# A change to a kernel

A Trainium2 kernel in Tile for eight cores. Each change is traced through the code before it is run; then its result is given, and at the end why.

## The inputs

From the reference program:

~~~python
D_MODEL = 1024
BATCH = 1
SEQ = 2048
DEPTH = 1
CHUNK = 64
Q_BLOCK = 128
EPS = 1e-6
D_MIX = D_MODEL
M_HEADS = 4
M_WIDTH = D_MIX // 2
M_HEAD_DIM = M_WIDTH // M_HEADS
CONV_WIDTH = 4
A_HEADS = 4
A_WIDTH = D_MIX - M_WIDTH
A_HEAD_DIM = A_WIDTH // A_HEADS
A_QK_DIM = A_HEAD_DIM // 2
IN_SIZES = (2 * M_WIDTH, M_WIDTH, M_WIDTH, M_HEADS, M_HEADS, A_WIDTH, A_WIDTH, A_WIDTH)
IN_COLS = sum(IN_SIZES)
IN_SPLITS = tuple(int(s) for s in np.cumsum(IN_SIZES)[:-1])
N_GROUPS = 4
EXPERTS_PER_GROUP = 8
N_EXPERTS = N_GROUPS * EXPERTS_PER_GROUP
TOP_K = 2
D_EXPERT = D_MODEL // 2
MOE_BLOCK = 256
kernel_name = 'hymba_mlstm_diffattn_hmoe_block'
_drawn_inputs = setup_float32
def setup_float32(seed: int = 0) -> dict:
    key = jax.random.key(0)
    ks = jax.random.split(key, 24)
    nrm = jax.random.normal
    f32 = jnp.float32
    L = DEPTH
    gain = lambda k, n: 1.0 + 0.01 * nrm(k, (L, n), f32)
    return {
        'x': nrm(ks[0], (BATCH, SEQ, D_MODEL), f32),
        'norm1_w': gain(ks[1], D_MODEL),
        'w_in': nrm(ks[2], (L, D_MODEL, IN_COLS), f32) * D_MODEL ** -0.5,
        'b_igate': 0.1 * nrm(ks[3], (L, M_HEADS), f32),
        'b_fgate': jnp.linspace(3.0, 6.0, M_HEADS, dtype=f32)[None, :] + 0.1 * nrm(ks[4], (L, M_HEADS), f32),
        'conv_w': nrm(ks[5], (L, CONV_WIDTH, 2 * M_WIDTH), f32) * CONV_WIDTH ** -0.5,
        'conv_b': 0.01 * nrm(ks[6], (L, 2 * M_WIDTH), f32),
        'm_norm_w': gain(ks[7], M_HEAD_DIM),
        'q_norm_w': gain(ks[8], A_QK_DIM),
        'k_norm_w': gain(ks[9], A_QK_DIM),
        'lambda_q1': 0.1 * nrm(ks[10], (L, A_QK_DIM), f32),
        'lambda_k1': 0.1 * nrm(ks[11], (L, A_QK_DIM), f32),
        'lambda_q2': 0.1 * nrm(ks[12], (L, A_QK_DIM), f32),
        'lambda_k2': 0.1 * nrm(ks[13], (L, A_QK_DIM), f32),
        'a_norm_w': gain(ks[14], A_HEAD_DIM),
        'w_out': nrm(ks[15], (L, D_MIX, D_MODEL), f32) * D_MIX ** -0.5,
        'norm2_w': gain(ks[16], D_MODEL),
        'w_group': nrm(ks[17], (L, D_MODEL, N_GROUPS), f32) * D_MODEL ** -0.5,
        'b_group': 0.01 * nrm(ks[18], (L, N_GROUPS), f32),
        'w_expert': nrm(ks[19], (L, D_MODEL, N_EXPERTS), f32) * D_MODEL ** -0.5,
        'b_expert': 0.01 * nrm(ks[20], (L, N_EXPERTS), f32),
        'w_gate': nrm(ks[21], (L, N_EXPERTS, D_MODEL, D_EXPERT), f32) * D_MODEL ** -0.5,
        'w_up': nrm(ks[22], (L, N_EXPERTS, D_MODEL, D_EXPERT), f32) * D_MODEL ** -0.5,
        'w_down': nrm(ks[23], (L, N_EXPERTS, D_EXPERT, D_MODEL), f32) * D_EXPERT ** -0.5,
    }
def setup_float32(seed=0):
    import zlib
    import numpy as np
    out = dict(_drawn_inputs(seed))
    spreads = {}
    factors = {'b_igate': 64.0,
     'conv_b': 4.506,
     'm_norm_w': 3.869,
     'q_norm_w': 5.106,
     'k_norm_w': 4.231,
     'lambda_q1': 5.857,
     'a_norm_w': 4.498,
     'norm2_w': 3.208,
     'b_group': 5.835,
     'b_expert': 4.807}
    for name, (base, spread) in spreads.items():
        noise = np.random.default_rng([zlib.crc32(name.encode()), seed]).standard_normal(out[name].shape)
        drawn = base * np.exp(spread * noise) if base else spread * noise
        out[name] = __import__('jax').numpy.asarray(drawn.astype(out[name].dtype))
    for name, factor in factors.items():
        out[name] = (out[name] * factor).astype(out[name].dtype)
    return out
def setup_inputs():
    return {k: jnp.asarray(v).astype(jnp.bfloat16) for k, v in setup_float32(0).items()}
~~~

## The kernel

This version passes the check below. Parts that the changes do not touch are left out, as marked.

~~~python
import math
from contextlib import ExitStack
import concourse.bass as bass
from concourse import mybir
A = mybir.AluOpType
AF = mybir.ActivationFunctionType
AX = mybir.AxisListType
F32 = mybir.dt.float32
BF = mybir.dt.bfloat16
F16 = mybir.dt.float16
I32 = mybir.dt.int32
U32 = mybir.dt.uint32
GROUPS = [list(range(8))]
# ... lines 14 to 19 stand in the diff
def kernel(tc, ins, outs):
    nc = tc.nc
    V, S, G, T = nc.vector, nc.scalar, nc.gpsimd, nc.tensor
    dma = nc.sync.dma_start
    out = outs[0]
    pid = nc.partition_id()
    head = pid // 2
    def dump(name, ap, shape, dt=F32):
        if DBG:
            d = nc.dram_tensor("dbg_" + name, list(shape), dt, kind="Internal")
            dma(out=d[tuple(slice(None) for _ in shape)], in_=ap)
    xall = [nc.dram_tensor(f"xall{a}", [1024, 1024], BF, kind="Internal") for a in range(2)]
    pc = [nc.dram_tensor(f"pc{a}", [1024, 1024], BF, kind="Internal") for a in range(2)]
    es = ExitStack()
    with es:
        per = es.enter_context(tc.sbuf_pool(name="per", bufs=1))
        ps = es.enter_context(tc.psum_pool(name="ps", bufs=2))
        sm = es.enter_context(tc.sbuf_pool(name="sm", bufs=2))
        def pst(tag, shape, dt=F32):
            return ps.tile(shape, dt, name="ps_" + tag, tag=tag)
        identf = per.tile([128, 128], F32, name="identf")
        G.memset(identf[:], 0.0)
        G.affine_select(out=identf[:], in_=identf[:], compare_op=A.not_equal, fill=1.0, base=0, pattern=[[-1, 128]], channel_multiplier=1)
        identb = per.tile([128, 128], BF, name="identb")
        V.tensor_copy(identb[:], identf[:])
        identh = per.tile([128, 128], F16, name="identh")
        V.tensor_copy(identh[:], identf[:])
# ... lines 47 to 51 left out
        G.affine_select(out=us[:], in_=onesf[:], compare_op=A.is_gt, fill=0.0, base=0, pattern=[[1, 128]], channel_multiplier=-1)
        cmask = per.tile([128, 4, 128], BF, name="cmask")
        G.memset(cmask[:], 0.0)
        G.affine_select(out=cmask[:], in_=cmask[:], compare_op=A.is_ge, fill=NEG, base=0, pattern=[[0, 4], [1, 128]], channel_multiplier=-1)
# ... lines 56 to 62 left out
        G.iota(iota8[:], pattern=[[1, 8]], base=0, channel_multiplier=0, allow_small_or_imprecise_dtypes=True)
        zer16 = per.tile([128, 128], F32, name="zer16")
        V.memset(zer16[:], 0.0)
        pidf = per.tile([128, 1], F32, name="pidf")
        V.tensor_copy(pidf[:], iota8[:, bass.ds(pid, 1)])
        i88 = per.tile([128, 4], F32, name="i88")
        V.tensor_scalar(out=i88[:], in0=iota8[:, 0:4], scalar1=8.0, scalar2=None, op0=A.mult)
        pg4 = per.tile([128, 4], F32, name="pg4")
        V.tensor_scalar(out=pg4[:], in0=i88[:], scalar1=pidf[:], scalar2=None, op0=A.add)
        usm1 = per.tile([128, 128], F16, name="usm1")
        V.tensor_scalar(out=usm1[:], in0=us[:], scalar1=-1.0, scalar2=None, op0=A.add)
        def rsqrt_into(outt, x, scale, eps, n):
            t = sm.tile([128, 16], F32, name="rst", tag="rst")
            V.tensor_scalar(out=t[:, 0:n], in0=x, scalar1=scale, scalar2=eps, op0=A.mult, op1=A.add)
            G.tensor_tensor(out=outt, in0=t[:, 0:n], in1=mhalf[:, 0:n], op=A.pow)
        def run(*gens):
            for g in gens:
                for _ in g:
                    pass
        def step(g, n=1):
            for _ in range(n):
                next(g, None)
        ENG = {mybir.EngineType.PE, mybir.EngineType.DVE, mybir.EngineType.Activation, mybir.EngineType.Pool}
# ... lines 86 to 91 left out
        V.tensor_copy(oh16[:], identf[0:16, 0:16].unsqueeze(2).to_broadcast([16, 16, 128]))
        x = ins["x"][0]
        xts = []
        def load_x(i):
            t = pb2.tile([128, 1024], BF, name="xin", tag="xin", bufs=6)
            dma(out=t[:], in_=x[i * 128:(i + 1) * 128, :])
            xts.append(t)
        load_x(0)
        vr = per.tile([28, 128], BF, name="vr")
        dma(out=vr[0:8, :], in_=ins["norm1_w"][0].rearrange("(k p) -> k p", p=128))
        wv = ins["w_in"][0].rearrange("(k p) n -> p k n", p=128)
        wA = pP.tile([128, 8, 386], BF, name="wA")
        wG = pP.tile([128, 8, 8], BF, name="wG")
        wB = pP.tile([128, 8, 256], BF, name="wB")
        dma(out=wA[:, :, 0:64], in_=wv[:, :, bass.ds(pid * 64 + 2056, 64)])
        dma(out=wA[:, :, 64:128], in_=wv[:, :, bass.ds(pid * 64 + 2568, 64)])
        dma(out=wG[:], in_=wv[:, :, 2048:2056])
        dma(out=wA[:, :, 130:258], in_=wv[:, :, bass.ds(head * 128 + 3080, 128)])
        dma(out=wA[:, :, 258:322], in_=wv[:, :, bass.ds(pid * 64 + 1024, 64)])
        dma(out=wA[:, :, 322:386], in_=wv[:, :, bass.ds(pid * 64 + 1536, 64)])
        for i in range(1, 4):
            load_x(i)
        dma(out=wB[:, :, 0:128], in_=wv[:, :, bass.ds(head * 128, 128)])
        dma(out=wB[:, :, 128:256], in_=wv[:, :, bass.ds(head * 128 + 512, 128)])
        bqk = pP.tile([128, 2, 64], BF, name="bqk")
        dma(out=bqk[:, 0, :], in_=ins["q_norm_w"][0].partition_broadcast(128))
        dma(out=bqk[:, 1, :], in_=ins["k_norm_w"][0].partition_broadcast(128))
        dma(out=vr[16:20, :], in_=ins["conv_w"][0][:, bass.ds(head * 128, 128)])
        dma(out=vr[20:24, :], in_=ins["conv_w"][0][:, bass.ds(head * 128 + 512, 128)])
        dma(out=vr[24:25, :], in_=ins["conv_b"][:, bass.ds(head * 128, 128)])
        dma(out=vr[25:26, :], in_=ins["conv_b"][:, bass.ds(head * 128 + 512, 128)])
        dma(out=vr[8:16, :], in_=ins["norm2_w"][0].rearrange("(k p) -> k p", p=128))
        dma(out=vr[26:27, :], in_=ins["m_norm_w"][:, :])
        dma(out=vr[27:28, :], in_=ins["a_norm_w"][:, :])
        for i in range(4, 16):
            load_x(i)
        bgt = per.tile([128, 2, 4], BF, name="bgt")
        dma(out=bgt[:, 0, :], in_=ins["b_igate"][0].partition_broadcast(128))
        dma(out=bgt[:, 1, :], in_=ins["b_fgate"][0].partition_broadcast(128))
        lamv = pP.tile([128, 4, 64], BF, name="lamv")
        for k, nme in enumerate(["lambda_q1", "lambda_k1", "lambda_q2", "lambda_k2"]):
            dma(out=lamv[:, k, :], in_=ins[nme][0].partition_broadcast(128))
        brb = per.tile([128, 36], BF, name="brb")
        dma(out=brb[:, 0:4], in_=ins["b_group"][0].partition_broadcast(128))
        dma(out=brb[:, 4:36], in_=ins["b_expert"][0].partition_broadcast(128))
        w2b = per.tile([128, 1024], BF, name="w2b")
        dma(out=w2b[:], in_=ins["norm2_w"][0].partition_broadcast(128))
        wrb = per.tile([128, 8, 36], BF, name="wrb")
        dma(out=wrb[:, :, 0:4], in_=ins["w_group"][0].rearrange("(k p) n -> p k n", p=128))
        dma(out=wrb[:, :, 4:36], in_=ins["w_expert"][0].rearrange("(k p) n -> p k n", p=128))
        xo = per.tile([128, 2, 1024], BF, name="xo")
        for a in range(2):
            dma(out=xo[:, a, :], in_=x[bass.ds(pid * 128 + a * 1024, 128), :])
        eg, eu, ed = {}, {}, {}
        def load_expert(pool, g, which="gu", gate=False):
            for nme, key, dct in (("g", "w_gate", eg), ("u", "w_up", eu)):
                if nme in which:
                    t = pool.tile([128, 8, 512], BF, name=f"e{nme}{g}")
                    if gate:
                        G.tensor_copy(t[0:1, 0, 0:1], rcv[1][0:1, 0, 0:1])
                    dma(out=t[:], in_=ins[key][0][bass.ds(pid + 8 * g, 1)].rearrange("e (k p) f -> p (e k) f", p=128))
                    dct[g] = t
        def load_down(pool, g):
            td = pool.tile([128, 4, 1024], BF, name=f"ed{g}")
            dma(out=td[:], in_=ins["w_down"][0][bass.ds(pid + 8 * g, 1)].rearrange("e (k p) f -> p (e k) f", p=128))
            ed[g] = td
        x1 = [per.tile([128, 1024], F32, name=f"x1{a}") for a in range(2)]
        zt = x1[0][:, 0:512].bitcast(BF)
        V.memset(x1[0][:, 0:512], 0.0)
        vc = per.tile([128, 28], F32, name="vc")
        pv = pst("tp", [128, 28], BF)
        T.transpose(pv[:, 0:8], vr[0:8, :], identb[0:8, 0:8])
        V.tensor_copy(vc[:, 0:8], pv[:, 0:8])
        w1s = per.tile([128, 8], F32, name="w1s")
        V.tensor_scalar(out=w1s[:], in0=vc[:, 0:8], scalar1=32.0, scalar2=None, op0=A.mult)
# ... lines 167 to 176 left out
        def small_vectors():
            pv = pst("tp", [128, 28], BF)
            T.transpose(pv[:, 0:28], vr[0:28, :], identb[0:28, 0:28])
# ... lines 180 to 185 left out
            V.tensor_reduce(out=lsum[:], in_=lp[:], axis=AX.X, op=A.add)
            S.activation(out=lexp[:], in_=lsum[:], func=AF.Exp)
            V.scalar_tensor_tensor(out=neglam[:], in0=lexp[:, 1:2], scalar=-(0.8 - 0.6), in1=lexp[:, 0:1], op0=A.add, op1=A.subtract)
            V.tensor_copy(gb[:].unsqueeze(2), bgt[:, :, bass.ds(head, 1)])
            V.tensor_copy(brt[:], brb[:])
            for kt in range(8):
                G.tensor_scalar(out=wr[:, kt, :], in0=wrb[:, kt, :], scalar1=vc[:, 8 + kt:9 + kt], scalar2=None, op0=A.mult)
        oh8 = pP.tile([8, 4, 128], F16, name="oh8")
        oh8s = pP.tile([8, 4], F32, name="oh8s")
        V.tensor_reduce(out=oh8s[:], in_=identf[0:8, 0:8].rearrange("p (j h) -> p j h", h=2), axis=AX.X, op=A.add)
        V.tensor_copy(oh8[:], oh8s[:].unsqueeze(2).to_broadcast([8, 4, 128]))
# ... lines 197 to 199 left out
        mm = pB.tile([128, 16, 2, 65], F16, name="mm")
# ... lines 201 to 207 left out
        def stage_x(g):
            xTg = pb2.tile([128, 8, 512], BF, name="xT", tag="xT")
            xT.append(xTg)
            for j in range(4):
                i = 4 * g + j
                pt = pst("tp", [128, 8, 128], BF)
                for kt in range(8):
                    T.transpose(pt[:, kt, :], xts[i][:, kt * 128:(kt + 1) * 128], identb[:])
                (V.tensor_copy if j % 2 == 0 else S.copy)(xTg[:, :, j * 128:(j + 1) * 128], pt[:])
                junk = pb2.tile([128, 1024], BF, name="junk", tag="junk")
                S.activation(out=junk[:], in_=xts[i][:], func=AF.Square, accum_out=ss[:, i:i + 1])
# ... lines 219 to 221 left out
            G.tensor_tensor(out=rs[:, 4 * g:4 * g + 4], in0=t4[:], in1=mhalf[:, 0:4], op=A.pow)
            rhl = pb2.tile([128, 4, 2], F16, name="rhl", tag="rhl")
            V.tensor_copy(rhl[:, :, 0], rs[:, 4 * g:4 * g + 4])
            V.tensor_tensor(out=rhl[:, :, 1], in0=rs[:, 4 * g:4 * g + 4], in1=rhl[:, :, 0], op=A.subtract)
            rbs[g] = rhl
        def stage_proj(g):
# ... lines 228 to 230 left out
            for j in range(4):
                i = 4 * g + j
                pa = pst("mm", [128, 386])
# ... lines 234 to 240 left out
                S.copy(qk[:, j, :], pa[:, 0:130])
                V.tensor_scalar(out=vx[:, i, 0:128], in0=pa[:, 130:258], scalar1=rs[:, i:i + 1], scalar2=None, op0=A.mult)
                V.tensor_scalar(out=mm[:, i, :, 0:64], in0=pa[:, 258:386].rearrange("p (a f) -> p a f", a=2), scalar1=rs[:, i:i + 1], scalar2=None, op0=A.mult)
            V.tensor_tensor(out=gt[:, 4 * g:4 * g + 4, :], in0=qk[:, :, 128:130], in1=rs[:, 4 * g:4 * g + 4].unsqueeze(2).to_broadcast([128, 4, 2]), op=A.mult)
        def stage_qk(g):
# ... lines 246 to 275 left out
            pt = pst("tp", [128, 2, 512], F16)
# ... lines 277 to 281 left out
            pt = pst("tp", [128, 512], F16)
# ... lines 283 to 313 left out
        def attn_max(g, tag="mm"):
# ... lines 315 to 325 left out
            pt = pst("tp", [128, 512], F16)
# ... lines 327 to 372 left out
        for kt in range(8):
            V.tensor_scalar(out=whi[:, kt, :], in0=wA[:, kt, :], scalar1=w1s[:, kt:kt + 1], scalar2=None, op0=A.mult)
            V.scalar_tensor_tensor(out=wlo[:, kt, :], in0=wA[:, kt, 0:130], scalar=w1s[:, kt:kt + 1], in1=whi[:, kt, 0:130], op0=A.mult, op1=A.subtract)
        for kt in range(8):
# ... lines 377 to 400 left out
        V.scalar_tensor_tensor(out=fab[:], in0=gif[:, 1, :], scalar=-1.0, in1=gif[:, 1, :], op0=A.mult, op1=A.min)
        fe = pB.tile([128, 16], F32, name="fe")
        S.activation(out=fe[:], in_=fab[:], func=AF.Exp)
        fl = pB.tile([128, 16], F32, name="fl")
        S.activation(out=fl[:], in_=fe[:], func=AF.Ln, bias=1.0)
        V.scalar_tensor_tensor(out=gif[:, 1, :], in0=gif[:, 1, :], scalar=0.0, in1=fl[:], op0=A.min, op1=A.subtract)
# ... lines 407 to 413 left out
        V.tensor_tensor_scan(out=bi[:], data0=gr[:, 1, :], data1=zer16[0:16, :], initial=0.0, op0=A.add, op1=A.add)
# ... lines 415 to 418 left out
        V.tensor_scalar(out=R3[:, 2, :], in0=bi[:], scalar1=off[:], scalar2=None, op0=A.add)
        V.tensor_tensor(out=R3[:, 0, :], in0=gr[:, 0, :], in1=R3[:, 2, :], op=A.subtract)
        cm = pB.tile([16, 128], F32, name="cm")
        V.tensor_tensor_scan(out=cm[:], data0=R3[:, 0, :], data1=R3[:, 0, :], initial=0.0, op0=A.max, op1=A.max)
# ... lines 423 to 428 left out
        V.tensor_tensor_scan(out=mrw[:, 1:17], data0=trow[:], data1=trow[:], initial=0.0, op0=A.max, op1=A.max)
# ... lines 430 to 433 left out
        V.tensor_scalar(out=R3[:, 1, :], in0=cm[:], scalar1=mpc[:], scalar2=None, op0=A.max)
        nml = pB.tile([16, 2, 128], F16, name="nml")
        V.tensor_scalar(out=nml[:, 0, :], in0=R3[:, 1, :], scalar1=-1.0, scalar2=None, op0=A.mult)
        V.scalar_tensor_tensor(out=nml[:, 1, :], in0=R3[:, 1, :], scalar=-1.0, in1=nml[:, 0, :], op0=A.mult, op1=A.subtract)
# ... lines 438 to 448 left out
        V.tensor_scalar(out=ab[:], in0=tok[:, 0, :], scalar1=LSC, scalar2=None, op0=A.add)
        ge = pB.tile([128, 4, 16], F32, name="ge")
        V.tensor_tensor(out=ge[:, 0, :], in0=tok[:, 0, :], in1=mbc[:, 1:17], op=A.subtract)
        V.scalar_tensor_tensor(out=ge[:, 1, :], in0=mbc[:, 0:16], scalar=LSC, in1=tok[:, 1, :], op0=A.add, op1=A.subtract)
        V.tensor_tensor(out=ge[:, 2, :], in0=mbc[:, 0:16], in1=mbc[:, 1:17], op=A.subtract)
        V.scalar_tensor_tensor(out=ge[:, 3, :], in0=tok[:, 2, :], scalar=-1.0, in1=tok[:, 1, :], op0=A.mult, op1=A.subtract)
        V.tensor_scalar(out=ge[:, 3, :], in0=ge[:, 3, :], scalar1=85.0, scalar2=None, op0=A.min)
        gx = pB.tile([128, 4, 16], F32, name="gx")
        S.activation(out=gx[:], in_=ge[:], func=AF.Exp)
# ... lines 458 to 469 left out
        for a in range(2):
            for k in range(8):
                dma(out=pc[a][k * 128:(k + 1) * 128, :], in_=zt)
        pM = es.enter_context(tc.sbuf_pool(name="pM", bufs=1))
        pd2 = es.enter_context(tc.sbuf_pool(name="pd2", bufs=2))
        esC = ExitStack()
        pC = esC.enter_context(tc.sbuf_pool(name="pC", bufs=2))
        wo = pC.tile([128, 8, 1024], BF, name="wo", bufs=1)
        dma(out=wo[:], in_=ins["w_out"][0].rearrange("(k p) n -> p k n", p=128))
        attn(0)
        Chs = []
        def mlstm(g):
            pk = pst("tp", [128, 4, 128], F16)
# ... lines 483 to 486 left out
            S.copy(ktok[:], pk[:])
            wvt = pb2.tile([128, 4, 65], F16, name="wvt", tag="wvt")
            V.tensor_tensor(out=wvt[:], in0=mm[:, 4 * g:4 * g + 4, 0, :], in1=gx[:, 0, 4 * g:4 * g + 4].unsqueeze(2).to_broadcast([128, 4, 65]), op=A.mult)
            pu = pst("mm", [128, 4, 65])
            for j in range(4):
                T.matmul(pu[:, j, :], lhsT=ktok[:, j, :], rhs=wvt[:, j, :], start=True, stop=True)
            for j in range(4):
# ... lines 494 to 500 left out
                S.copy(Ch[:], C[:])
                Chs.append((Ch, C))
            pd = pst("s", [128, 4, 128])
            T.matmul(pd[:].rearrange("p a b -> p (a b)"), lhsT=identb[:], rhs=cmask[:].rearrange("p a b -> p (a b)"), start=True, stop=False, skip_group_check=True)
# ... lines 505 to 508 left out
            for j in range(4):
                S.activation(out=D[:, j, :], in_=pd[:, j, :], func=AF.Exp, bias=ab[:, 4 * g + j:4 * g + j + 1])
            pS = pst("s", [128, 4, 128])
# ... lines 512 to 516 left out
            pn = pst("mm", [128, 4, 65])
            for j in range(4):
                T.matmul(pn[:, j, :], lhsT=Pm[:, j, :], rhs=mm[:, 4 * g + j, 0, :], start=True, stop=True)
            nt = pb2.tile([128, 4, 65], F32, name="nt", tag="nt", bufs=1)
            pi = pst("s", [128, 4, 65])
# ... lines 522 to 529 left out
            V.tensor_tensor(out=ni[:, j0:4, :], in0=pi[:, j0:4, :], in1=gx[:, 1, 4 * g + j0:4 * g + 4].unsqueeze(2).to_broadcast([128, n, 65]), op=A.mult)
# ... lines 531 to 538 left out
            S.activation(out=tg_[:], in_=mm[:, 4 * g:4 * g + 4, 1, 0:64], func=AF.Tanh, scale=0.5)
            hh = pb2.tile([128, 4, 64], F32, name="hh", tag="hh", bufs=1)
            V.tensor_tensor(out=hh[:], in0=nt[:, :, 0:64], in1=rc[:].unsqueeze(2).to_broadcast([128, 4, 64]), op=A.mult)
# ... lines 542 to 546 left out
        h2 = [per.tile([128, 1024], BF, name=f"h2{a}") for a in range(2)]
        rt = [per.tile([128, 8], F32, name=f"rt{a}") for a in range(2)]
        rall = per.tile([128, 2, 8, 8], F32, name="rall")
# ... lines 550 to 553 left out
        def exchange_in(a):
            with tc.collective(replica_groups=GROUPS, shared_outs=[rcv[a][:]], sems=1) as cc:
                inc = cc.remote_dma_broadcast_einops(rcv[a][:], snd[a][:], remote_sem=cc.sems[0], rearrange="R p S f -> S p R f")
                cc.wait_inc(cc.sems[0], inc, acquire=[rcv[a][:]])
        cst = {}
        def c1(a):
            rv = rcv[a][:].rearrange("p (h c) f -> p h c f", c=2)
            of = pC.tile([128, 4, 128], F32, name="of", tag="of", bufs=1)
            sqa = pC.tile([128, 2, 512], F32, name="sqa", tag="c4", bufs=1)
            s8 = pC.tile([128, 8], F32, name="s8c", tag="s8")
            S.activation(out=sqa[:, 0].rearrange("p (h c f) -> p h c f", h=4, c=2), in_=rv[:, :, :, 128:192], func=AF.Square)
            V.scalar_tensor_tensor(out=of[:], in0=rv[:, :, 1, 0:128], scalar=neglam[:], in1=rv[:, :, 0, 0:128], op0=A.mult, op1=A.add)
            S.activation(out=sqa[:, 1].rearrange("p (h f) -> p h f", h=4), in_=of[:], func=AF.Square)
            for k in range(2):
                V.tensor_reduce(out=s8[:, 4 * k:4 * k + 4], in_=sqa[:, k].rearrange("p (h f) -> p h f", h=4), axis=AX.X, op=A.add)
            rn = pC.tile([128, 8], F32, name="rnc", tag="rn")
            rsqrt_into(rn[:], s8[:], 1.0 / 128, EPS, 8)
            yield
            hc = pC.tile([128, 1024], F16, name="hc", tag="hc", bufs=1)
            V.tensor_tensor(out=hc[:, 0:512].rearrange("p (h c f) -> p h c f", h=4, c=2), in0=rv[:, :, :, 128:192],
                            in1=rn[:, 0:4].unsqueeze(2).unsqueeze(3).to_broadcast([128, 4, 2, 64]), op=A.mult)
            V.tensor_tensor(out=hc[:, 512:1024].rearrange("p (h f) -> p h f", h=4), in0=of[:],
                            in1=rn[:, 4:8].unsqueeze(2).to_broadcast([128, 4, 128]), op=A.mult)
            cst[a] = hc
        def c23(a):
            hc = cst[a]
            pt = pst("tp", [128, 8, 128], F16)
            for kt in range(8):
                T.transpose(pt[:, kt, :], hc[:, kt * 128:(kt + 1) * 128], identh[:])
            hT = pC.tile([128, 8, 128], F16, name="hT", tag="hT", bufs=1)
            S.activation(out=hT[:, 0:4, :], in_=pt[:, 0:4, :], func=AF.Copy, scale=vc[:, 26:27])
            V.tensor_scalar(out=hT[:, 4:8, :], in0=pt[:, 4:8, :], scalar1=wan[:], scalar2=None, op0=A.mult)
            yield
# ... lines 587 to 589 left out
            def x1t(hf):
                pt = pst("s", [128, 4, 128])
                for k in range(4):
                    kt = hf * 4 + k
                    T.transpose(pt[:, k, :], x1[a][:, kt * 128:(kt + 1) * 128], identf[:])
                S.copy(x1T[:, hf * 4:hf * 4 + 4, :], pt[:])
            for n in range(2):
                px = pst("mm", [128, 512])
# ... lines 598 to 601 left out
                S.activation(out=junk[:, ns], in_=x1[a][:, ns], func=AF.Square, accum_out=s2[:, n:n + 1])
                if n == 0:
                    yield
            x1t(0)
            yield
# ... lines 607 to 616 left out
            yield
            pl = pst("mm", [128, 36])
# ... lines 619 to 631 left out
            S.activation(out=ee[:], in_=gp[:, 0:4], func=AF.Exp, bias=nm[:], accum_out=sg[:])
# ... lines 633 to 635 left out
            V.tensor_scalar(out=ohg[:], in0=i88[:], scalar1=g8[:], scalar2=None, op0=A.is_equal)
            el = pC.tile([128, 4, 8], F32, name="el", tag="el")
            V.tensor_tensor(out=el[:], in0=lg[:].rearrange("p (g e) -> p g e", g=4), in1=ohg[:].unsqueeze(2).to_broadcast([128, 4, 8]), op=A.mult)
            e8 = pC.tile([128, 8], F32, name="e8", tag="e8")
            V.tensor_reduce(out=e8[:], in_=el[:].rearrange("p g e -> p e g"), axis=AX.X, op=A.add)
# ... lines 641 to 643 left out
            V.tensor_tensor(out=dd[:], in0=t8[:, 1:2], in1=t8[:, 0:1], op=A.subtract)
            S.activation(out=dd[:], in_=dd[:], func=AF.Exp)
            j8 = pC.tile([128, 8], U32, name="j8", tag="j8")
            V.max_index(out=j8[:], in_max=t8[:], in_values=e8[:])
            V.tensor_scalar(out=rt[a][:, 0:2], in0=j8[:, 0:2], scalar1=g8[:], scalar2=None, op0=A.add)
            dv = pC.tile([128, 1], F32, name="dv", tag="dv")
            V.scalar_tensor_tensor(out=dv[:], in0=dd[:], scalar=1.0, in1=sg[:], op0=A.add, op1=A.mult)
            V.reciprocal(rt[a][:, 2:3], dv[:])
            V.tensor_tensor(out=rt[a][:, 3:4], in0=rt[a][:, 2:3], in1=dd[:], op=A.mult)
            exchange_rt(a)
            exchange_h2(a, 1)
        def exchange_h2(a, n):
            ns = slice(n * 512, (n + 1) * 512)
            xo_v = xall[a][:, ns].rearrange("(r p) d -> p r d", r=8)
            with tc.collective(replica_groups=GROUPS, shared_outs=[xall[a][:, ns]], sems=1) as cc:
                inc = cc.remote_dma_broadcast_einops(xo_v, h2[a][:, ns], remote_sem=cc.sems[0], repeat="R p d -> S p R d")
                cc.wait_inc(cc.sems[0], inc, acquire=[xall[a][:, ns]])
        def exchange_rt(a):
            with tc.collective(replica_groups=GROUPS, shared_outs=[rall[:, a]], sems=1, stream="rt") as cc:
                inc = cc.remote_dma_broadcast_einops(rall[:, a], rt[a][:], remote_sem=cc.sems[0], repeat="R p e -> S p R e")
                cc.wait_inc(cc.sems[0], inc, acquire=[rall[:, a]])
        iot = pM.tile([128, 4 * CAP], F16, name="iot")
        G.iota(iot[:], pattern=[[301, 4], [1, CAP]], base=1, channel_multiplier=0, allow_small_or_imprecise_dtypes=True)
        goff = pM.tile([128, 4], F32, name="goff")
        G.iota(goff[:], pattern=[[301, 4]], base=1, channel_multiplier=0, allow_small_or_imprecise_dtypes=True)
        rstm = pM.tile([128, 4, 8], F32, name="rstm")
        V.memset(rstm[:], 1.0)
        V.memset(rstm[:, :, 0:1], 0.0)
# ... lines 672 to 687 stand in the diff
        disp = {}
        def dispatch_tiles(a):
            mt = lambda name, shape, dt=F32: pM.tile(shape, dt, name=f"{name}{a}")
            disp[a] = dict(xg=[pd2.tile([128, 1024], BF, name="xg", tag="xg", bufs=4) for _ in range(4)], sidx=mt("sidx", [128, 4], I32),
                           wsl=mt("wsl", [128, 4]), cb=mt("cb", [128, 5]), nxi=mt("nxi", [128, 1], I32), osl=mt("osl", [128, 8]))
        def dispatch(a, tag):
            o = disp[a]
            mt = lambda name, shape, dt=F32: pM.tile(shape, dt, name=name, tag=name, bufs=1)
            ra = rall[:, a]
            va = val[:, a]
            eq = mt("eq", [128, 2, 4, 8])
            V.tensor_tensor(out=eq[:], in0=ra[:, :, 0:2].rearrange("p t k -> p k t").unsqueeze(2).to_broadcast([128, 2, 4, 8]),
                            in1=pg4[:].unsqueeze(1).unsqueeze(3).to_broadcast([128, 2, 4, 8]), op=A.is_equal)
            mk = mt("mk", [128, 4, 8], F16)
            V.tensor_tensor(out=mk[:], in0=eq[:, 0], in1=eq[:, 1], op=A.add)
            incl = mt("incl", [128, 4, 8], F16)
            mkf = mk[:].rearrange("p g t -> p (g t)")
            V.tensor_tensor_scan(out=incl[:].rearrange("p g t -> p (g t)"), data0=rstm[:].rearrange("p g t -> p (g t)"), data1=mkf, initial=0.0, op0=A.mult, op1=A.add)
            pcu = pst(tag, [128, 4, 9])
            T.matmul(pcu[:, :, 0:8], lhsT=onesh[:], rhs=incl[:], start=True, stop=False, skip_group_check=True)
            T.matmul(pcu[:, :, 0:8], lhsT=usm1[:], rhs=mk[:], start=False, stop=True, skip_group_check=True)
            T.matmul(pcu[:, :, 8:9], lhsT=onesh[:], rhs=incl[:, :, 7:8], start=False, stop=True, skip_group_check=True)
            eqw = mt("eqw", [128, 2, 4, 8])
            V.tensor_tensor(out=eqw[:], in0=ra[:, :, 2:4].rearrange("p t k -> p k t").unsqueeze(2).to_broadcast([128, 2, 4, 8]), in1=eq[:], op=A.mult)
            ws = mt("ws", [128, 8])
            V.tensor_reduce(out=ws[:], in_=eqw[:].rearrange("p k g t -> p t (k g)"), axis=AX.X, op=A.add)
            V.tensor_scalar(out=va[:, :, 1], in0=ws[:], scalar1=0.5, scalar2=None, op0=A.mult)
            V.scalar_tensor_tensor(out=va[:, :, 2], in0=ws[:], scalar=0.5, in1=va[:, :, 1], op0=A.mult, op1=A.subtract)
            yield
            key = mt("key", [128, 4, 8])
            V.scalar_tensor_tensor(out=key[:], in0=pcu[:, :, 0:8], scalar=300.0, in1=goff[:].unsqueeze(2).to_broadcast([128, 4, 8]), op0=A.min, op1=A.add)
            V.tensor_tensor(out=key[:], in0=key[:], in1=mk[:], op=A.mult)
            sl = mt("sl", [128, 8])
            V.tensor_reduce(out=sl[:], in_=key[:].rearrange("p g t -> p t g"), axis=AX.X, op=A.add)
            psl = pst(tag, [128, 4, 4])
            for t in range(8):
                oh = pd2.tile([128, 4 * CAP], F16, name="oh", tag="oh", bufs=2)
                V.tensor_scalar(out=oh[:], in0=iot[:], scalar1=sl[:, t:t + 1], scalar2=None, op0=A.is_equal)
                for sb in range(4):
# ... lines 727 to 741 stand in the diff
            V.memset(cb[:, 0:1], 0.0)
            V.tensor_tensor_scan(out=cb[:, 1:5], data0=nbx[:], data1=zer16[:, 0:4], initial=0.0, op0=A.add, op1=A.add)
            nxi = o["nxi"]
            V.tensor_copy(nxi[:], cb[:, 4:5])
# ... lines 746 to 771 stand in the diff
                for kt in range(8):
                    T.matmul(pu_[:, f, :], lhsT=wu[:, kt, f * 128:(f + 1) * 128], rhs=xgT[:, kt, :], start=(kt == 0), stop=(kt == 7))
                yield
# ... lines 775 to 872 stand in the diff
                pf = pst("o", [128, 512])
                for r in range(8):
# ... lines 875 to 882 stand in the diff
                for n in range(2):
                    cc.wait_inc(cc.sems[n], incs[n], acquire=[ev[n][:]])
            for n in range(2):
                dma(out=out[0, a * 1024:(a + 1) * 1024, n * 512:(n + 1) * 512].rearrange("(r p) d -> p r d", r=8), in_=ev[n][:])
        exchange_in(0)
        attn_max(2)
        run(c1(0))
        attn(2, 0, 6)
        run(c23(0))
        attn(2, 6)
        attn_max(3)
        mlstm(2)
# ... lines 895 to 901 stand in the diff
        pD = es.enter_context(tc.sbuf_pool(name="pD", bufs=1, side="right", reuse_waits="tile"))
        with tc.manual_schedule(engines=ENG):
            load_expert(pD, 2, "u", gate=True)
# ... lines 905 to 915 stand in the diff
            step(u[0], 3)
            step(u[1], 3)
            run(k1)
            step(u[1], 3)
            step(k2)
            run(d[0])
            step(k2, 2)
# ... lines 923 to 984 stand in the diff
~~~

## The check

Each version is built for the chip and then run in the instruction-level simulator with its race detector on. The run must end, and the outputs must be finite and agree with the reference within bounds. A version can fail by a data race, a semaphore race, a deadlock, NaN or inf, wrong values, a read of memory that it has not written, or a refusal by the build. The simulator fills memory that was never written with NaN and refuses most reads of bytes that still belong to an earlier tile. Tile gives a tile its slot at its first write; tiles of one tag take their slots in the order in which the code first writes them, while other ready work may be reordered; a deadlock over slots is found when the kernel is built.

## Change 1, to the kernel above

~~~diff
--- before.py
+++ after.py
@@ -14,6 +14,7 @@
 DBG = False
 EPS = 1e-6
 CAP = 128
+XC = 64
 NEG = -30000.0
 def input_shard_spec():
     return {}
@@ -672,16 +673,17 @@
         val = pM.tile([128, 2, 8, 4], F16, name="val")
         G.iota(val[:, :, :, 0], pattern=[[0, 2], [128, 8]], base=0, channel_multiplier=1, allow_small_or_imprecise_dtypes=True)
         G.memset(val[:, :, :, 3:4], 1.0)
-        io7 = pM.tile([128, 4, 7], F32, name="io7")
-        G.iota(io7[:], pattern=[[0, 4], [128, 7]], base=128, channel_multiplier=0, allow_small_or_imprecise_dtypes=True)
-        def slot_index(a, psl, nb, pool, sfx=""):
-            idx = pool.tile([128, nb], I32, name=f"idx{a}_{nb}{sfx}", tag=f"idx{a}_{nb}{sfx}", bufs=1)
+        NXB = (1024 - CAP) // XC
+        iox = pM.tile([128, 4, NXB], F32, name="iox")
+        G.iota(iox[:], pattern=[[0, 4], [XC, NXB]], base=CAP, channel_multiplier=0, allow_small_or_imprecise_dtypes=True)
+        def slot_index(psl, nb, rows=128):
+            idx = pM.tile([rows, nb], I32, name=f"idx{nb}", tag=f"idx{nb}", bufs=1)
             V.tensor_copy(idx[:], psl[:, :, 0])
             return idx
-        def finish_slots(psl, nb, pool, sidx, wsl, sfx=""):
-            sv = pool.tile([128, nb, 4], F32, name=f"sv{nb}{sfx}", tag=f"sv{nb}{sfx}", bufs=1)
+        def finish_slots(psl, nb, sidx, wsl, rows=128):
+            sv = pM.tile([rows, nb, 4], F32, name=f"sv{nb}", tag=f"sv{nb}", bufs=1)
             V.tensor_copy(sv[:], psl[:])
-            sif = pool.tile([128, nb], F32, name=f"sif{nb}{sfx}", tag=f"sif{nb}{sfx}", bufs=1)
+            sif = pM.tile([rows, nb], F32, name=f"sif{nb}", tag=f"sif{nb}", bufs=1)
             V.tensor_scalar(out=sif[:], in0=sv[:, :, 3], scalar1=-4096.0, scalar2=4096.0, op0=A.mult, op1=A.add)
             V.tensor_tensor(out=sidx[:], in0=sif[:], in1=sv[:, :, 0], op=A.add)
             V.tensor_tensor(out=wsl[:], in0=sv[:, :, 1], in1=sv[:, :, 2], op=A.add)
@@ -727,15 +729,15 @@
                     T.matmul(psl[:, sb, :], lhsT=oh[:, sb * 128:(sb + 1) * 128], rhs=va[:, t, :], start=(t == 0 and sb == 0), stop=(t == 7), skip_group_check=True)
                 if t == 3:
                     yield
-            idx = slot_index(a, psl, 4, pM)
+            idx = slot_index(psl, 4)
             for g in range(4):
                 G.indirect_dma_start(out=o["xg"][g][:], out_offset=None, in_=xall[a][:, :], in_offset=bass.IndirectOffsetOnAxis(ap=idx[:, g:g + 1], axis=0))
             yield
-            finish_slots(psl, 4, pM, o["sidx"], o["wsl"])
+            finish_slots(psl, 4, o["sidx"], o["wsl"])
             pos = mt("pos", [128, 4, 9])
             V.tensor_copy(pos[:], pcu[:])
-            ex = mt("ex", [128, 4, 7])
-            V.tensor_tensor(out=ex[:], in0=pos[:, :, 8:9].to_broadcast([128, 4, 7]), in1=io7[:], op=A.is_gt)
+            ex = mt("ex", [128, 4, NXB])
+            V.tensor_tensor(out=ex[:], in0=pos[:, :, 8:9].to_broadcast([128, 4, NXB]), in1=iox[:], op=A.is_gt)
             nbx = mt("nbx", [128, 4])
             V.tensor_reduce(out=nbx[:], in_=ex[:], axis=AX.X, op=A.add)
             cb = o["cb"]
@@ -746,26 +748,26 @@
             ox = mt("ox", [128, 4, 8])
             V.scalar_tensor_tensor(out=ox[:], in0=pos[:, :, 0:8], scalar=float(CAP), in1=mk[:], op0=A.is_ge, op1=A.mult)
             cbs = mt("cbs", [128, 4])
-            V.tensor_scalar(out=cbs[:], in0=cb[:, 0:4], scalar1=128.0, scalar2=-127.0, op0=A.mult, op1=A.add)
+            V.tensor_scalar(out=cbs[:], in0=cb[:, 0:4], scalar1=float(XC), scalar2=1.0 - CAP, op0=A.mult, op1=A.add)
             ov = mt("ov", [128, 4, 8])
             V.tensor_tensor(out=ov[:], in0=pos[:, :, 0:8], in1=cbs[:].unsqueeze(2).to_broadcast([128, 4, 8]), op=A.add)
             V.tensor_tensor(out=ov[:], in0=ov[:], in1=ox[:], op=A.mult)
             osl = o["osl"]
             V.tensor_reduce(out=osl[:], in_=ov[:].rearrange("p g t -> p t g"), axis=AX.X, op=A.add)
         hids = {}
-        def turn(xg, tag="xgT", bufs=2):
-            xgT = pd2.tile([128, 8, CAP], BF, name=tag, tag=tag, bufs=bufs)
-            pt = pst("tp", [128, 8, 128], BF)
+        hids = {}
+        def turn(xg, n=CAP):
+            xgT = pd2.tile([128, 8, n], BF, name=f"xgT{n}", tag=f"xgT{n}", bufs=2 if n == CAP else 1)
+            pt = pst("tp", [128, 8, n], BF)
             for kt in range(8):
-                T.transpose(pt[:, kt, :], xg[:, kt * 128:(kt + 1) * 128], identb[:])
+                T.transpose(pt[:, kt, :], xg[0:n, kt * 128:(kt + 1) * 128], identb[0:n, 0:n])
             V.tensor_copy(xgT[:], pt[:])
             return xgT
-        def up(key, xgT, g):
-            wg, wu = eg[g], eu[g]
+        def up(key, xgT, wg, wu, n=CAP):
             hid = pd2.tile([128, 4, CAP], BF, name="hid", tag="hid")
             hids[key] = hid
-            pg_ = pst("mm", [128, 4, CAP])
-            pu_ = pst("s", [128, 4, CAP])
+            pg_ = pst("mm", [128, 4, n])
+            pu_ = pst("s", [128, 4, n])
             for f in range(4):
                 for kt in range(8):
                     T.matmul(pg_[:, f, :], lhsT=wg[:, kt, f * 128:(f + 1) * 128], rhs=xgT[:, kt, :], start=(kt == 0), stop=(kt == 7))
@@ -775,98 +777,86 @@
                 if f % 2 == 1:
                     fs = slice(f - 1, f + 1)
                     sl_ = pd2.tile([128, 2, CAP], F32, name="sl_", tag="sl_")
-                    S.activation(out=sl_[:], in_=pg_[:, fs, :], func=AF.Tanh, scale=0.5)
-                    V.scalar_tensor_tensor(out=sl_[:], in0=sl_[:], scalar=1.0, in1=pg_[:, fs, :], op0=A.add, op1=A.mult)
-                    V.tensor_tensor(out=hid[:, fs, :], in0=pu_[:, fs, :], in1=sl_[:], op=A.mult)
+                    S.activation(out=sl_[:, :, 0:n], in_=pg_[:, fs, :], func=AF.Tanh, scale=0.5)
+                    V.scalar_tensor_tensor(out=sl_[:, :, 0:n], in0=sl_[:, :, 0:n], scalar=1.0, in1=pg_[:, fs, :], op0=A.add, op1=A.mult)
+                    V.tensor_tensor(out=hid[:, fs, 0:n], in0=pu_[:, fs, :], in1=sl_[:, :, 0:n], op=A.mult)
                     yield
-        def down(key, a, wd, sidx, wsl):
+        def down(key, a, wd, sidx, wsl, n=CAP):
             hid = hids[key]
             y = pd2.tile([128, 1024], BF, name="yo", tag="yo")
-            for n in range(2):
-                py = pst("o", [128, 512])
+            for h in range(2):
+                py = pst("o", [n, 512])
                 for f in range(4):
-                    T.matmul(py[:], lhsT=hid[:, f, :], rhs=wd[:, f, n * 512:(n + 1) * 512], start=(f == 0), stop=(f == 3))
-                if n == 0:
-                    S.activation(out=y[:, 0:512], in_=py[:], func=AF.Copy, scale=wsl)
+                    T.matmul(py[:], lhsT=hid[:, f, 0:n], rhs=wd[:, f, h * 512:(h + 1) * 512], start=(f == 0), stop=(f == 3))
+                if h == 0:
+                    S.activation(out=y[0:n, 0:512], in_=py[:], func=AF.Copy, scale=wsl)
                     yield
                 else:
-                    V.tensor_scalar(out=y[:, 512:1024], in0=py[:], scalar1=wsl, scalar2=None, op0=A.mult)
-            G.indirect_dma_start(out=pc[a][:, :], out_offset=bass.IndirectOffsetOnAxis(ap=sidx, axis=0), in_=y[:], in_offset=None, bounds_check=1023, oob_is_err=False)
+                    V.tensor_scalar(out=y[0:n, 512:1024], in0=py[:], scalar1=wsl, scalar2=None, op0=A.mult)
+            G.indirect_dma_start(out=pc[a][:, :], out_offset=bass.IndirectOffsetOnAxis(ap=sidx, axis=0), in_=y[0:n, :], in_offset=None, bounds_check=1023, oob_is_err=False)
             yield
-        def ffn_block(a, xg, g, sidx, wsl):
-            run(up("x", turn(xg, "xgTx", 1), g), down("x", a, ed[g], sidx, wsl))
+        def ffn_up(a, g, xgT):
+            return up((a, g), xgT, eg[g], eu[g])
         def ffn_down(a, g):
             o = disp[a]
             yield from down((a, g), a, ed[g], o["sidx"][:, g:g + 1], o["wsl"][:, g:g + 1])
-        def overflow_slots(a, sls, sfx=""):
-            psl = pst("mm", [128, 1, 4])
+        xs, xw = {}, {}
+        def extra_prep(a, tag, ctr=None):
+            o = disp[a]
+            mt = lambda name, shape, dt=F32: pM.tile(shape, dt, name=name, tag=name, bufs=1)
+            osl, cbx = o["osl"], mt("cbx", [128, 4])
+            if ctr is None:
+                V.tensor_scalar(out=cbx[:], in0=o["cb"][:, 1:5], scalar1=0.0, scalar2=None, op0=A.is_le)
+            else:
+                osl = mt("sls", [128, 8])
+                V.tensor_scalar(out=osl[:], in0=o["osl"][:], scalar1=ctr[:], scalar2=None, op0=A.subtract)
+                V.tensor_scalar(out=cbx[:], in0=o["cb"][:, 1:5], scalar1=float(XC), scalar2=ctr[:], op0=A.mult, op1=A.is_le)
+            oh = pd2.tile([128, 8, XC], F16, name="oh", tag="oh", bufs=2)
+            V.tensor_tensor(out=oh[:], in0=iot[:, 0:XC].unsqueeze(1).to_broadcast([128, 8, XC]), in1=osl[:].unsqueeze(2).to_broadcast([128, 8, XC]), op=A.is_equal)
+            gf = mt("gf", [128, 1])
+            V.tensor_reduce(out=gf[:], in_=cbx[:], axis=AX.X, op=A.add)
+            V.tensor_scalar(out=gf[:], in0=gf[:], scalar1=3.0, scalar2=8.0, op0=A.min, op1=A.mult)
+            ei = mt(f"ei{a}", [128, 1], I32)
+            V.tensor_tensor(out=ei[:], in0=gf[:], in1=pidf[:], op=A.add)
+            yield
+            psl = pst(tag, [XC, 1, 4])
             for t in range(8):
-                oh = pd2.tile([128, 4 * CAP], F16, name="oh", tag="oh", bufs=2)
-                V.tensor_scalar(out=oh[:, 0:128], in0=iot[:, 0:128], scalar1=sls[:, t:t + 1], scalar2=None, op0=A.is_equal)
-                T.matmul(psl[:, 0, :], lhsT=oh[:, 0:128], rhs=val[:, a, t, :], start=(t == 0), stop=(t == 7))
-            idx = slot_index(a, psl, 1, pM, sfx)
-            xg = pd2.tile([128, 1024], BF, name="xg5" + sfx, tag="yo" if sfx else "xg5", bufs=2 if sfx else 1)
+                T.matmul(psl[:, 0, :], lhsT=oh[:, t, :], rhs=val[:, a, t, :], start=(t == 0), stop=(t == 7))
+            idx = slot_index(psl, 1, XC)
+            xg = pd2.tile([XC, 1024], BF, name="xg5", tag="xg5", bufs=1)
             G.indirect_dma_start(out=xg[:], out_offset=None, in_=xall[a][:, :], in_offset=bass.IndirectOffsetOnAxis(ap=idx[:, 0:1], axis=0))
-            sidx = pM.tile([128, 1], I32, name=f"osidx{a}{sfx}", tag=f"osidx{a}{sfx}", bufs=1)
-            wsl = pM.tile([128, 1], F32, name=f"owsl{a}{sfx}", tag=f"owsl{a}{sfx}", bufs=1)
-            finish_slots(psl, 1, pM, sidx, wsl, sfx)
-            return (sidx, wsl), xg
-        def block_group(a, ctr):
-            gq = pM.tile([128, 4], F32, name="gq", tag="gq", bufs=1)
-            if ctr is None:
-                V.tensor_scalar(out=gq[:], in0=disp[a]["cb"][:, 1:5], scalar1=0.0, scalar2=None, op0=A.is_le)
-            else:
-                V.tensor_scalar(out=gq[:], in0=disp[a]["cb"][:, 1:5], scalar1=128.0, scalar2=ctr, op0=A.mult, op1=A.is_le)
-            gf = pM.tile([128, 1], F32, name="gf", tag="gf", bufs=1)
-            V.tensor_reduce(out=gf[:], in_=gq[:], axis=AX.X, op=A.add)
-            return gf
-        def overflow_prep(a):
-            cb = disp[a]["cb"]
-            slots, xg = overflow_slots(a, disp[a]["osl"])
-            gf = block_group(a, None)
-            gs = pM.tile([128, 2], F32, name="gs", tag="gs", bufs=1)
-            V.tensor_scalar(out=gs[:, 0:1], in0=cb[:, 4:5], scalar1=1.0, scalar2=None, op0=A.is_equal)
-            V.tensor_scalar(out=gs[:, 1:2], in0=cb[:, 4:5], scalar1=1.0, scalar2=5.0, op0=A.is_gt, op1=A.mult)
-            V.scalar_tensor_tensor(out=gs[:, 0:1], in0=gf[:], scalar=1.0, in1=gs[:, 0:1], op0=A.add, op1=A.mult)
-            si = pM.tile([128, 1], I32, name=f"si{a}")
-            V.tensor_tensor(out=si[:], in0=gs[:, 0:1], in1=gs[:, 1:2], op=A.add)
-            return slots, xg, si
+            sidx, wsl = mt(f"xsidx{a}", [XC, 1], I32), mt(f"xwsl{a}", [XC, 1])
+            finish_slots(psl, 1, sidx, wsl, XC)
+            xs[a] = (xg, sidx, wsl, ei)
+        def extra_expert(a):
+            return nc.values_load(xs[a][3][0:1, 0:1], engines=[mybir.EngineType.SP], min_val=0, max_val=31)
+        def load_extra(e, which, gate=None):
+            for nme in which:
+                t, key = xw[nme], {"g": "w_gate", "u": "w_up", "d": "w_down"}[nme]
+                if gate is not None:
+                    G.tensor_copy(t[0:1, 0, 0:1], gate)
+                dma(out=t[:], in_=ins[key][0][bass.ds(e, 1)].rearrange("e (k p) f -> p (e k) f", p=128))
+        def extra_up(a):
+            return up(("x", a), turn(xs[a][0], XC), xw["g"], xw["u"], XC)
+        def extra_down(a):
+            yield from down(("x", a), a, xw["d"], xs[a][1][:, 0:1], xs[a][2][:, 0:1], XC)
         def more_blocks(a):
             o = disp[a]
-            n = nc.values_load(o["nxi"][0:1, 0:1], min_val=0, max_val=8)
-            ctr = pM.tile([128, 1], F32, name=f"ctr{a}")
-            V.memset(ctr[:], 0.0)
-            with tc.For_i(0, n, 1):
-                sls = pM.tile([128, 8], F32, name="sls", tag="sls", bufs=1)
-                V.tensor_scalar(out=sls[:], in0=o["osl"][:], scalar1=ctr[:], scalar2=None, op0=A.subtract)
-                gf = block_group(a, ctr[:])
-                gi = pM.tile([128, 1], I32, name="gi", tag="gi", bufs=1)
-                V.tensor_copy(gi[:], gf[:])
-                (sidx2, wsl2), xg2 = overflow_slots(a, sls, "L")
-                gv = nc.values_load(gi[0:1, 0:1], min_val=0, max_val=3)
-                for g in tc.Switch(gv, 4):
-                    ffn_block(a, xg2, g, sidx2[:, 0:1], wsl2[:, 0:1])
-                V.tensor_scalar(out=ctr[:], in0=ctr[:], scalar1=128.0, scalar2=None, op0=A.add)
-        def select(prep):
-            return nc.values_load(prep[2][0:1, 0:1], min_val=0, max_val=5)
-        def switch(a, prep, sel, work):
-            (sidx, wsl), xg5, _ = prep
-            for arm in tc.Switch(sel, 6, hint=f"ov{a}"):
-                with tc.manual_schedule(engines=ENG):
-                    if 1 <= arm <= 4:
-                        work(lambda: up("x", turn(xg5, "xgTx", 1), arm - 1), down("x", a, ed[arm - 1], sidx[:, 0:1], wsl[:, 0:1]))
-                    else:
-                        work(None, None)
-                if arm == 5:
-                    more_blocks(a)
-        def ret_in(a):
-            rp = [pR.tile([128, 8, 512], BF, name=f"rp{a}{n}", tag=f"rp{n}") for n in range(2)]
+            n = nc.values_load(o["nxi"][0:1, 0:1], min_val=0, max_val=16)
+            with tc.If(n > 1, preferred_fallthrough_block=False):
+                ctr = pM.tile([128, 1], F32, name=f"ctr{a}")
+                V.memset(ctr[:], float(XC))
+                with tc.For_i(1, n, 1):
+                    run(extra_prep(a, "mm", ctr))
+                    load_extra(extra_expert(a), "gud")
+                    run(extra_up(a), extra_down(a))
+                    V.tensor_scalar(out=ctr[:], in0=ctr[:], scalar1=float(XC), scalar2=None, op0=A.add)
+        def ret_in(a, rp):
             src = pc[a][:, :].rearrange("(s p) d -> p s d", s=8)
             with tc.collective(replica_groups=GROUPS, shared_outs=[rp[0][:], rp[1][:]], sems=2) as cc:
                 incs = [cc.remote_dma_broadcast_einops(rp[n][:], src[:, :, n * 512:(n + 1) * 512], remote_sem=cc.sems[n], rearrange="R p S d -> S p R d") for n in range(2)]
                 for n in range(2):
                     cc.wait_inc(cc.sems[n], incs[n], acquire=[rp[n][:]])
-            return rp
         def ret_sum(a, rp):
             fo = [pR.tile([128, 512], BF, name=f"fo{a}{n}", tag=f"fo{n}") for n in range(2)]
             for n in range(2):
@@ -875,8 +865,7 @@
                     T.matmul(pf[:], lhsT=identb[:], rhs=rp[n][:, r, :], start=(r == 0), stop=(r == 7))
                 V.tensor_tensor(out=fo[n][:], in0=pf[:], in1=x1[a][:, n * 512:(n + 1) * 512], op=A.add)
             return fo
-        def ret_out(a, rp):
-            ev = [pR.tile([128, 8, 512], BF, name=f"ev{a}{n}", tag=f"ev{n}") for n in range(2)]
+        def ret_out(a, rp, ev):
             fo = ret_sum(a, rp)
             with tc.collective(replica_groups=GROUPS, shared_outs=[ev[0][:], ev[1][:]], sems=2, stream="ret") as cc:
                 incs = [cc.remote_dma_broadcast_einops(ev[n][:], fo[n][:], remote_sem=cc.sems[n], repeat="R p d -> S p R d") for n in range(2)]
@@ -895,7 +884,7 @@
         mlstm(3)
         dispatch_tiles(0)
         run(dispatch(0, "mm"))
-        prep0 = overflow_prep(0)
+        run(extra_prep(0, "mm"))
         attn(3)
         exchange_in(1)
         esB.close()
@@ -905,11 +894,12 @@
             load_down(pD, 2)
             load_expert(pD, 3)
             load_down(pD, 3)
+            xw.update({n: pD.tile([128, 8, 512], BF, name="x" + n) for n in "gu"})
             xg = disp[0]["xg"]
             xt0 = turn(xg[0])
             xt1 = turn(xg[1])
-            u = [up((0, 0), xt0, 0), up((0, 1), xt1, 1)]
-            d = [ffn_down(0, g) for g in range(2)]
+            u = [ffn_up(0, 0, xt0), ffn_up(0, 1, xt1)]
+            d = [ffn_down(0, g) for g in range(4)]
             k1, k2 = c1(1), c23(1)
             step(u[0], 3)
             step(k1)
@@ -923,62 +913,63 @@
             xt2 = turn(xg[2])
             step(k2)
             step(d[1])
-            sel0 = select(prep0)
-            tc.switch_hint({e: sel0 for e in ENG}, 6, label="ov0")
             run(k2)
+            xe = extra_expert(0)
+            load_extra(xe, "g", rall[0:1, 1, 0, 0:1])
             run(d[1])
             xt3 = turn(xg[3])
-        dispatch_tiles(1)
-        def work0(xup, xdown):
-            u2, u3 = up((0, 2), xt2, 2), up((0, 3), xt3, 3)
-            d2 = ffn_down(0, 2)
+            dispatch_tiles(1)
+            u2, u3 = ffn_up(0, 2, xt2), ffn_up(0, 3, xt3)
             dp = dispatch(1, "tp")
-            step(u2, 3)
-            step(dp)
-            step(u2, 2)
+            step(u2, 5)
             step(dp)
             step(u2)
+            step(d[2])
+            step(dp)
             step(u3)
             step(dp)
             step(u3, 2)
-            run(d2)
+            run(d[2])
             step(u3, 3)
+            run(d[3])
             run(dp)
-            if xup:
-                run(xup())
-            run(ffn_down(0, 3))
-            if xup:
-                run(xdown)
-        switch(0, prep0, sel0, work0)
         esC.close()
         pR = es.enter_context(tc.sbuf_pool(name="pR", bufs=1, reuse_waits="tile"))
-        rp = ret_in(0)
+        rp = [pR.tile([128, 8, 512], BF, name=f"rp{n}") for n in range(2)]
+        xw["d"] = pR.tile([128, 4, 1024], BF, name="xd")
         with tc.manual_schedule(engines=ENG):
             xg = disp[1]["xg"]
+            load_extra(xe, "ud", xg[3][0:1, 0:1])
             xt0 = turn(xg[0])
             xt1 = turn(xg[1])
-            u = [up((1, 0), xt0, 0), up((1, 1), xt1, 1)]
-            run(u[0])
-            prep1 = overflow_prep(1)
-            run(u[1])
-            sel1 = select(prep1)
-            ret_out(0, rp)
+            run(ffn_up(1, 0, xt0))
+            run(ffn_up(1, 1, xt1))
+            ux = extra_up(0)
+            run(ffn_down(1, 0))
+            step(ux, 3)
+            p1 = extra_prep(1, "tp")
+            step(p1)
+            step(ux, 3)
+            run(ffn_down(1, 1))
+            run(extra_down(0))
+            run(p1)
+        more_blocks(0)
+        ret_in(0, rp)
+        xe = extra_expert(1)
+        load_extra(xe, "gud")
+        with tc.manual_schedule(engines=ENG):
             xt2 = turn(xg[2])
-            run(ffn_down(1, 0))
-            u2 = up((1, 2), xt2, 2)
-            step(u2, 3)
             xt3 = turn(xg[3])
-            tc.switch_hint({e: sel1 for e in ENG}, 6, label="ov1")
-            step(u2, 3)
-            run(ffn_down(1, 1))
+            run(ffn_up(1, 2, xt2))
+            u3 = ffn_up(1, 3, xt3)
+            step(u3, 3)
             run(ffn_down(1, 2))
-        def work1(xup, xdown):
-            run(up((1, 3), xt3, 3))
-            if xup:
-                run(xup())
+            step(u3, 3)
+            ret_out(0, rp, (eg[0], eu[0]))
+            ux = extra_up(1)
             run(ffn_down(1, 3))
-            if xup:
-                run(xdown)
-        switch(1, prep1, sel1, work1)
-        rp = ret_in(1)
-        ret_out(1, rp)
+            run(ux)
+            run(extra_down(1))
+        more_blocks(1)
+        ret_in(1, rp)
+        ret_out(1, rp, (eg[1], eu[1]))
~~~

### Trace

1. The diff, hunk by hunk.
   - `XC = 64` is added: the extra block has 64 rows.
   - `io7` becomes `iox` [128, 4, 14]. `slot_index` and `finish_slots` take `rows`, and their tags become `idx{nb}`, `sv{nb}`, `sif{nb}` in `pM`.
   - In `dispatch`, `ex` is [128, 4, 14] and `cbs` uses XC.
   - `turn`, `up` and `down` take a width `n`. The tags are `xgT128` (2 slots) and `xgT64` (1 slot).
   - The Switch arms are removed. `extra_prep`, `extra_expert`, `load_extra`, `extra_up` and `extra_down` are new. Their tags are `cbx`, `sls`, `gf`, `ei{a}`, `xsidx{a}`, `xwsl{a}`, `oh`, and `xg5` with `bufs=1`.
   - `more_blocks` becomes an `If(n > 1)` around `For_i(1, n, 1)`.
   - `ret_in` and `ret_out` receive their buffers. `ev` is now `eg[i]`, `eu[i]`.
   - The main line gains `xw` tiles in `pD` and `pR`, and a new order of steps.

2. Overflow arithmetic. NXB = (1024 − 128)//64 = 14, and the thresholds are 128, 192, …, 960. A group with 129 tokens passes only 128, so it gets one block; 193 tokens give two. `cbs` = 64·cb − 127, so position 128 gets ov = 1 + 64·cb. The first 64 columns of `iot` are 1..64, so block 0 takes slots 1..64. A trip with `ctr` = 64k subtracts 64k. Tokens that do not overflow get 0 through `ox` and match no column. The numbering is consistent.

3. Expert index. With `ctr=None`, `cbx` counts groups whose cumulative block count is ≤ 0, which is the group of block 0. With no overflow the count is 4, and `op0=A.min` with 3.0 makes it 3. Then 8·group + pid ≤ 31 agrees with `max_val=31`. For trip k the test is 64·cb ≤ 64k, also right. Empty slots have `sv[:, :, 3]` = 0, so `sidx` is at least 4096 and `bounds_check=1023` drops them. This closes.

4. Shapes and engines. `oh` [128, 8, 64] has 512 elements, as does [128, 4·CAP]. `lhsT=oh[:, t, :]` is [128, 64], which gives 64 output partitions, and `psl` is [64, 1, 4]. `turn` at n = 64 transposes `xg[0:64, …]` with `identb[0:64, 0:64]` into [128, 64] slices. `py` is [64, 512], one bank. Only Vector, Scalar and Tensor touch PSUM. The Pool work in the new functions is SBUF copies and DMA issue, which keeps the Trainium skill's PSUM page rule that GpSimd cannot touch PSUM.

5. Does `ffn_up` find its weights? `up` receives `eg[g]` at the call. The up weights of group 2 and both of group 3's are loaded by `load_expert(pD, …)` before `u2, u3`. The loads for groups 0 and 1, and for group 2's gate weights, are not printed. `d` makes four generators lazily, and `disp[0]` exists by then.

6. PSUM tags during `dispatch(1, "tp")`. `pcu` and `psl` take both `tp` slots. `turn(xg[3])` is issued before `dp` starts, and the next turn, `xt0`, comes after `run(dp)`. In the phase for a = 1, `step(p1)` stops at the yield before `psl`, so `p1` holds no `tp` slot while `ux` runs. No cycle arises there.

7. Extra weights. `xw["g"]` is first written by the Pool gate copy and then by the DMA, and `xw["u"]` and `xw["d"]` by `load_extra(xe, "ud", xg[3][0:1, 0:1])`. All come before `step(ux, 3)` and `extra_down(0)` consume them. The loop's later `load_extra(…, "gud")` rewrites the same tiles in program order, and Tile orders those writes after the earlier readers. No new slot is taken here.

8. Tag `xg5`, one slot. Who owns it, in code order?
   - First owner: `run(extra_prep(0, "mm"))` gathers into it. Its reader is `turn(xs[0][0], XC)`, called at `ux = extra_up(0)`.
   - Second owner: `p1 = extra_prep(1, "tp")`. `step(p1)` reaches only the first yield. `run(p1)`, after `run(extra_down(0))`, executes `xg = pd2.tile([XC, 1024], BF, name="xg5", tag="xg5", bufs=1)` and its gather. The first owner has been read by then, so the slot passes over. `xs[1]` now holds it.
   - Third owner: `more_blocks(0)` comes next. Its loop body has `run(extra_prep(0, "mm", ctr))`, which requests another `xg5` tile and writes it with `G.indirect_dma_start(out=xg[:], …)`.

9. When is the second owner released? Its only consumer is `turn(xs[1][0], XC)` inside `extra_up(1)`. That is a plain function, called at `ux = extra_up(1)` in the last `manual_schedule` block. This stands after `more_blocks(0)`, `ret_in(0, rp)` and the reload of `xw`. No earlier read of `xs[1][0]` exists: `extra_expert(1)` reads `xs[1][3]`, which is `ei1`.

10. Could that consumer move ahead of the loop? The loop body sits inside `tc.If` and `tc.For_i`, scheduled as a unit with nothing from outside interleaved. The transposes of `extra_up(1)` also belong to a `manual_schedule` block traced after it, and their evacuation feeds matmuls that need `xw` as reloaded after the loop. So the third owner waits for a release behind instructions that come after the loop, and those cannot be placed until the loop is. This is a cycle over one slot. It does not depend on the data: the body is traced whatever `n` is at run time.

11. Was there protection before? The removed `overflow_slots` used `tag="yo" if sfx else "xg5"`, so the loop gather (`sfx` = "L") drew from `yo` and never asked for the `xg5` slot. The new code drops that distinction and also moves the preparation of a = 1 in front of `more_blocks(0)`.

12. The same test on the other one-slot tags.
    - `ei1`, `xsidx1` and `xwsl1` carry the suffix `a`, so the loop for a = 0 asks for `ei0`, `xsidx0`, `xwsl0`. Those were last read by `extra_expert(0)` and `extra_down(0)`, both before the loop.
    - `cbx`, `gf`, `idx1`, `sv1`, `sif1` are read within `extra_prep` itself, before the loop.
    - `xgT64` of a = 0 is consumed by `run(extra_down(0))`'s predecessors, and `xgT64` of a = 1 is not yet written.
    - Only `xg5` stays live across the loop.

13. `more_blocks(1)` for comparison: `xs[1][0]` has been turned by then, and no later reader of `xg5` remains, so that loop gets its slot.

14. `ret_out(0, rp, (eg[0], eu[0]))` overwrites group 0's weights. The last readers are in `ffn_up(1, 0, xt0)`, traced earlier on the same core. Whether peers are also finished rests on `tc.collective` with `shared_outs`, as for the earlier buffers. For space, `pD` grows by 16 KiB, but the whole total cannot be formed because the pools of groups 0 and 1 are left out.

15. Weighing. The arithmetic, shapes and scatter bounds hold. The `xg5` cycle is certain on every schedule and would appear while slots are assigned at build, before any simulation. A space refusal or a collective race is only possible. The forecast is a deadlock over the single `xg5` slot, in the loop of `more_blocks(0)`.

Verdict before the run: it deadlocks (chance of passing: 5 in 100).

### Result

The version deadlocked.

~~~text
concourse.bass_interp.DeadlockException: Deadlock detected!
Tile xg5_3580 (needed by I-3543, BassTileConditionalBlock from kernel.py::846) is waiting for a slot of tag 'xg5' (without tag= or offset=, a tile's tag is its name) of pool 'pd2' (bufs=1); all of that tag's slots are held by xg5_3516.
If the tiles on a line above must be live at the same time, raise bufs= for their tag or give some of them another tag.
Core 0, ins I-3710, InstRemoteDMABroadcastHostgenTriggerAnt from kernel.py::857 deadlocked waiting for instruction I-3706, InstDMACopy from kernel.py::796 to complete in instruction I-3710
Core 0, ins I-3711, InstRemoteDMABroadcastHostgenTriggerAnt from kernel.py::857 deadlocked waiting for instruction I-3706, InstDMACopy from kernel.py::796 to complete in instruction I-3711
Core 0, ins I-3711, InstRemoteDMABroadcastHostgenTriggerAnt from kernel.py::857 deadlocked waiting for instruction I-3710, InstRemoteDMABroadcastHostgenTriggerAnt from kernel.py::857 to start in instruction I-3711
Core 0, ins I-3712, InstRemoteWaitInc from kernel.py::859 deadlocked waiting for instruction I-3710, InstRemoteDMABroadcastHostgenTriggerAnt from kernel.py::857 to complete in instruction I-3712
Core 0, ins I-3712, InstRemoteWaitInc from kernel.py::859 deadlocked waiting for instruction I-3711, InstRemoteDMABroadcastHostgenTriggerAnt from kernel.py::857 to start in instruction I-3712
Core 0, ins I-3713, InstRemoteWaitInc from kernel.py::859 deadlocked waiting for instruction I-3712, InstRemoteWaitInc from kernel.py::859 to start in instruction I-3713
Core 0, ins I-3724, InstDMACopy from kernel.py::838 deadlocked waiting for instruction I-3672, InstMatmult from kernel.py::773 to complete in instruction I-3724
Core 0, ins I-3724, InstDMACopy from kernel.py::838 deadlocked waiting for instruction I-3622, InstMatmult from concourse/kernel
~~~

## Trying a fix

Steps 8 to 11 hold: `xg5_3580`, needed by the conditional block I-3543, is the gather tile of the loop in `more_blocks(0)`, and `xg5_3516` is the a = 1 tile. A repair can take the loop's tile off that slot; tag `yo` again costs no space.

~~~diff
--- before.py
+++ after.py
@@ -824,5 +824,5 @@
                 T.matmul(psl[:, 0, :], lhsT=oh[:, t, :], rhs=val[:, a, t, :], start=(t == 0), stop=(t == 7))
             idx = slot_index(psl, 1, XC)
-            xg = pd2.tile([XC, 1024], BF, name="xg5", tag="xg5", bufs=1)
+            xg = pd2.tile([XC, 1024], BF, name="xg5", tag="xg5" if ctr is None else "yo", bufs=1 if ctr is None else 2)
             G.indirect_dma_start(out=xg[:], out_offset=None, in_=xall[a][:, :], in_offset=bass.IndirectOffsetOnAxis(ap=idx[:, 0:1], axis=0))
             sidx, wsl = mt(f"xsidx{a}", [XC, 1], I32), mt(f"xwsl{a}", [XC, 1])
~~~

The preparation of a = 1 keeps `xg5` across the loop. Before the loop every `y` has been scattered, and in the body `turn` reads the gathered tile while `y` takes the second `yo` slot, so no cycle remains. The pool total is unchanged. The chief risk is a fault hidden until now, such as a race around the reused `eg[0]`, `eu[0]` or the `xw` reloads, in a large change that has not yet run in the simulator. Chance of passing: 76 in 100.

The patched version passed the check.

The run confirms that the build orders every instruction and that the outputs agree with the reference; the patched version was not run on a chip. The patch cures the fault. It gives up no part of the change, but the loop's gather now shares two `yo` slots with `y`. The try's "Steps 8 to 11 hold" is too generous to step 10: its `xw` reason does not hold back the transposes. `more_blocks(1)` needed no repair, since `xs[1][0]` has been turned before it; the same line moves its gather to `yo` as well.

## Why change 1 failed

A conditional block is scheduled as one unit, so a slot that it needs to start must be released by work that can be scheduled before it. Here the release is by transposes behind it: they write a tile of tag `tp`, which `turn` inside the loop also writes, and tiles of one tag are first written in code order. The removed code was protected by `tag="yo" if sfx else "xg5"`, and by `prep1` standing after the first Switch with its loop.

On a chip. The build stops while the instructions are being ordered, so no program exists and nothing reaches a chip.

The trace in hindsight. The forecast was right, and by the true cause: steps 8 and 9 follow the `xg5` owners to the loop, and step 11 finds the lost `yo` tag.

Step 10 reaches the right conclusion, but its reason from `xw` holds back only the matmuls; the slot is freed by the transposes, and these are held by the order of the `tp` tiles. Step 12 is false in "Only `xg5` stays live across the loop": `ei1` is filled by `step(p1)`, and `xsidx1` and `xwsl1` by `run(p1)`, and all three are read after the loop, though under tags of their own.

Step 5 rested on left-out loads of groups 0 and 1, and step 14 on a space total that could not be formed; the patched version, which passed, settles both for the simulator.

To carry over. When work is moved ahead of a conditional block or a loop, list each tag that the block writes and check that the tile whose slot it needs has its last access, read or write, before the block. With one slot that is the tag's previous tile.
